# Depthwise convolution shared between VectorE and GpSimd, with VectorE partial sums kept in PSUM and the layer-norm statistics banks rearranged

A Trainium2 kernel in raw Bass, reviewed for correctness before it was run.

## The reference

~~~python
import math
import jax, jax.numpy as jnp
from jax import lax
import numpy as np
D_MODEL = 1024
BATCH = 1
SEQ = 512
DEPTH = 2
N_MIXERS = 2
N_CONV = (DEPTH + 1) // 2
N_ATTN = DEPTH // 2
CONV_WIDTH = 31
N_HEADS = 16
HEAD_DIM = D_MODEL // N_HEADS
BLOCK_Q = 128
PEER_HEADS = 8
PEER_DQ = 256
PEER_DQH = PEER_DQ // 2
N_KEYS = 128
N_EXPERTS = N_KEYS * N_KEYS
PEER_TOPK = 16
PEER_CHUNK = 128
ADA_CHUNKS = 6
EPS = 1e-6
kernel_name = 'hybrid_conv_stickbreak_peer_adaln'
def _rmsnorm(x, g):
    x32 = x.astype(jnp.float32)
    y = x32 * lax.rsqrt(jnp.mean(x32 * x32, axis=-1, keepdims=True) + EPS)
    return y.astype(x.dtype) * g
def _layernorm(x, g, b):
    x32 = x.astype(jnp.float32)
    mu = jnp.mean(x32, axis=-1, keepdims=True)
    var = jnp.mean(jnp.square(x32 - mu), axis=-1, keepdims=True)
    y = (x32 - mu) * lax.rsqrt(var + EPS)
    return y.astype(x.dtype) * g + b
def _conformer_conv(h, w_in, b_in, w_dw, b_dw, ln_g, ln_b, w_out, b_out):
    a, gate = jnp.split(h @ w_in + b_in, 2, axis=-1)
    u = a * jax.nn.sigmoid(gate)
    u = lax.conv_general_dilated(
        u, w_dw[:, None, :], window_strides=(1,),
        padding=[(CONV_WIDTH - 1, 0)],
        dimension_numbers=('NWC', 'WIO', 'NWC'),
        feature_group_count=D_MODEL) + b_dw
    u = jax.nn.silu(_layernorm(u, ln_g, ln_b))
    return u @ w_out + b_out
def _stick_breaking_attention(h, w_qkv, w_o):
    B, S, _ = h.shape
    qkv = (h @ w_qkv).reshape(B, S, 3, N_HEADS, HEAD_DIM)
    q = jnp.transpose(qkv[:, :, 0], (0, 2, 1, 3))
    k = jnp.transpose(qkv[:, :, 1], (0, 2, 1, 3))
    v = jnp.transpose(qkv[:, :, 2], (0, 2, 1, 3))
    scale = 1.0 / math.sqrt(HEAD_DIM)
    outs = []
    for blk in range(S // BLOCK_Q):
        q0 = blk * BLOCK_Q
        kend = q0 + BLOCK_Q
        qb = q[:, :, q0:kend]
        kb = k[:, :, :kend]
        vb = v[:, :, :kend]
        z = jnp.einsum('bhqd,bhkd->bhqk', qb, kb).astype(jnp.float32) * scale
        t_idx = q0 + jnp.arange(BLOCK_Q)[:, None]
        s_idx = jnp.arange(kend)[None, :]
        mask = s_idx < t_idx
        log_beta = jax.nn.log_sigmoid(z)
        log_1m = jnp.where(mask, -jax.nn.softplus(z), 0.0)
        log_w = log_beta + lax.cumsum(log_1m, axis=3, reverse=True) - log_1m
        a = jnp.where(mask, jnp.exp(log_w), 0.0).astype(vb.dtype)
        outs.append(jnp.einsum('bhqk,bhkd->bhqd', a, vb))
    o = jnp.concatenate(outs, axis=2)
    o = jnp.transpose(o, (0, 2, 1, 3)).reshape(B, S, N_HEADS * HEAD_DIM)
    return o @ w_o
def _peer(h, w_q, sub_keys, u_tab, v_tab):
    B, S, D = h.shape
    T = B * S
    hf = h.reshape(T, D)
    q = (hf @ w_q).reshape(T, PEER_HEADS, 2, PEER_DQH)
    s = jnp.einsum('thcd,hcnd->thcn', q, sub_keys).astype(jnp.float32)
    top_s, top_i = lax.top_k(s, PEER_TOPK)
    cand = (top_s[:, :, 0, :, None] + top_s[:, :, 1, None, :]).reshape(
        T, PEER_HEADS, PEER_TOPK * PEER_TOPK)
    best_s, best_c = lax.top_k(cand, PEER_TOPK)
    i1 = jnp.take_along_axis(top_i[:, :, 0], best_c // PEER_TOPK, axis=-1)
    i2 = jnp.take_along_axis(top_i[:, :, 1], best_c % PEER_TOPK, axis=-1)
    experts = i1 * N_KEYS + i2
    gates = jax.nn.softmax(best_s, axis=-1).astype(h.dtype)
    n_chunk = T // PEER_CHUNK
    hk = PEER_HEADS * PEER_TOPK
    xs = hf.reshape(n_chunk, PEER_CHUNK, D)
    es = experts.reshape(n_chunk, PEER_CHUNK, hk)
    gs = gates.reshape(n_chunk, PEER_CHUNK, hk)
    def chunk(args):
        xc, ec, gc = args
        u_sel = u_tab[ec]
        act = jax.nn.gelu(jnp.einsum('tkd,td->tk', u_sel, xc), approximate=False) * gc
        return jnp.einsum('tk,tkd->td', act, v_tab[ec])
    y = lax.map(chunk, (xs, es, gs))
    return y.reshape(B, S, D)
def setup_inputs(seed: int = 0) -> dict:
    key = jax.random.key(seed)
    ks = jax.random.split(key, 24)
    D = D_MODEL
    n = jax.random.normal
    f = jnp.float32
    inv = D ** -0.5
    return {
        'x': n(ks[0], (BATCH, SEQ, D), f),
        'c': n(ks[1], (BATCH, D), f),
        'ada_w': n(ks[2], (DEPTH, D, ADA_CHUNKS * D), f) * (0.5 * inv),
        'ada_b': n(ks[3], (DEPTH, ADA_CHUNKS * D), f) * 0.01,
        'norm_mix_g': 1.0 + 0.02 * n(ks[4], (DEPTH, D), f),
        'norm_ffn_g': 1.0 + 0.02 * n(ks[5], (DEPTH, D), f),
        'cv_w_in': n(ks[6], (N_CONV, D, 2 * D), f) * inv,
        'cv_b_in': n(ks[7], (N_CONV, 2 * D), f) * 0.01,
        'cv_w_dw': n(ks[8], (N_CONV, CONV_WIDTH, D), f) * CONV_WIDTH ** -0.5,
        'cv_b_dw': n(ks[9], (N_CONV, D), f) * 0.01,
        'cv_ln_g': 1.0 + 0.02 * n(ks[10], (N_CONV, D), f),
        'cv_ln_b': n(ks[11], (N_CONV, D), f) * 0.01,
        'cv_w_out': n(ks[12], (N_CONV, D, D), f) * inv,
        'cv_b_out': n(ks[13], (N_CONV, D), f) * 0.01,
        'sb_w_qkv': n(ks[14], (N_ATTN, D, 3 * N_HEADS * HEAD_DIM), f) * inv,
        'sb_w_o': n(ks[15], (N_ATTN, N_HEADS * HEAD_DIM, D), f) * (N_HEADS * HEAD_DIM) ** -0.5,
        'pk_w_q': n(ks[16], (DEPTH, D, PEER_HEADS * PEER_DQ), f) * inv,
        'pk_keys': n(ks[17], (DEPTH, PEER_HEADS, 2, N_KEYS, PEER_DQH), f) * PEER_DQH ** -0.5,
        'pk_u': n(ks[18], (DEPTH, N_EXPERTS, D), f) * inv,
        'pk_v': n(ks[19], (DEPTH, N_EXPERTS, D), f),
        'final_g': 1.0 + 0.02 * n(ks[20], (D,), f),
    }
def reference(x, c, ada_w, ada_b, norm_mix_g, norm_ffn_g, cv_w_in, cv_b_in, cv_w_dw,
              cv_b_dw, cv_ln_g, cv_ln_b, cv_w_out, cv_b_out, sb_w_qkv, sb_w_o,
              pk_w_q, pk_keys, pk_u, pk_v, final_g):
    c_act = jax.nn.silu(c)
    for i in range(DEPTH):
        mod = (c_act @ ada_w[i] + ada_b[i])[:, None, :]
        sh1, sc1, g1, sh2, sc2, g2 = jnp.split(mod, ADA_CHUNKS, axis=-1)
        h = _rmsnorm(x, norm_mix_g[i]) * (1.0 + sc1) + sh1
        j = i // N_MIXERS
        if i % N_MIXERS == 0:
            m = _conformer_conv(h, cv_w_in[j], cv_b_in[j], cv_w_dw[j], cv_b_dw[j],
                                cv_ln_g[j], cv_ln_b[j], cv_w_out[j], cv_b_out[j])
        else:
            m = _stick_breaking_attention(h, sb_w_qkv[j], sb_w_o[j])
        x = x + g1 * m
        h = _rmsnorm(x, norm_ffn_g[i]) * (1.0 + sc2) + sh2
        x = x + g2 * _peer(h, pk_w_q[i], pk_keys[i], pk_u[i], pk_v[i])
    return _rmsnorm(x, final_g)
_drawn_inputs = setup_inputs
def setup_inputs(seed=0):
    import zlib
    import numpy as np
    out = dict(_drawn_inputs(seed))
    spreads = {}
    factors = {'norm_mix_g': 2.736,
     'cv_b_in': 4.221,
     'cv_b_dw': 3.205,
     'cv_ln_g': 2.922,
     'cv_ln_b': 4.126,
     'cv_b_out': 3.014,
     'final_g': 2.939}
    for name, (base, spread) in spreads.items():
        noise = np.random.default_rng([zlib.crc32(name.encode()), seed]).standard_normal(out[name].shape)
        drawn = base * np.exp(spread * noise) if base else spread * noise
        out[name] = __import__('jax').numpy.asarray(drawn.astype(out[name].dtype))
    for name, factor in factors.items():
        out[name] = (out[name] * factor).astype(out[name].dtype)
    return out
~~~

## The kernel before

This version passed the check below.

Parts that the change does not touch are left out, as marked.

~~~python
from contextlib import ExitStack, contextmanager
import concourse.bass as bass
from concourse import mybir
F32 = mybir.dt.float32
I32 = mybir.dt.int32
U32 = mybir.dt.uint32
U16 = mybir.dt.uint16
BF16 = mybir.dt.bfloat16
ALU = mybir.AluOpType
ACT = mybir.ActivationFunctionType
AX = mybir.AxisListType
P = 128
D = 1024
SEQ = 512
DEPTH = 2
KB = D // P
TILES = SEQ // P
HALF = 2 * P
WIDTH = 31
HEADS = 16
HD = D // HEADS
PAIRS = HEADS // 2
PH = 8
NK = 128
TOPK = 16
PICKS = PH * TOPK
MANY, FEW = 4, 4
CAND = MANY * TOPK + (TOPK - MANY) * FEW
assert (MANY + 1) * (FEW + 1) > TOPK
EPS = 1e-6
LOWEST = -3.0e38
NC = 256
CHUNK = KB * NC
UR = 8
VR = 4
BATCH = 8
BATCHES = PICKS // BATCH
ROUNDS = 2
ROUND = NK // ROUNDS
GROUP = 8
GROUPS = HALF // GROUP
SPARE = 2
QUAD = 4
PER_BATCH = NK // (2 * BATCHES)
COLS = {}
# ... lines 46 to 50 left out
N_COLS = _at
ADA_CHUNKS = 6 * D // NC
STRIP = 32
STRIPS = P // STRIP
NOW = 8
QKV = [kind * 4 + j for j in range(4) for kind in range(3)]
AHEAD = (4, 8)
AMID = (5, 9)
REST = [_i for _i in QKV if _i not in AHEAD + AMID]
FIRST = 6
CHAIN = ([("glu", 0, h, i) for h in range(2) for i in range(8)] +
# ... lines 62 to 67 left out
NUMBER = {_c: _n for _n, _c in enumerate(CHAIN)}
LATE, SPARES = 6, 6
BESIDE = ({("glu", 0, 0, _i): [(0, _n) for _n in range(NOW + max(2 * _i - 2, 0), NOW + max(2 * _i, 1))] for _i in range(1, 8)} |
# ... lines 71 to 73 left out
AHEAD_AT = NUMBER["qkv", 1, 1, AHEAD[0]]
ADA = [_a for _c in CHAIN for _a in BESIDE.get(_c, ())]
OF_ADA = {_a: _n for _n, _a in enumerate(ADA)}
SH1, SC1, G1, SH2, SC2, G2 = range(0, ADA_CHUNKS, D // NC)
class Steps:
# ... lines 79 to 82 left out
    def __call__(self, instruction):
# ... lines 84 to 86 left out
        self.engine.wait_ge(self.sem, self.count)
    def behind(self, instruction):
        instruction.then_inc(self.sem, 1)
        self.engine.wait_ge(self.sem, self.count)
        self.count = self.count + 1
        self.static += 1
    def free(self, instruction):
        instruction.then_inc(self.sem, 1)
        self.count = self.count + 1
        self.static += 1
    def settle(self):
        self.engine.wait_ge(self.sem, self.count)
    @contextmanager
# ... lines 100 to 107 left out
def build(nc, a, out):
    with ExitStack() as ctx:
        def sb(name, shape, dt=F32):
            return ctx.enter_context(nc.sbuf_tensor(name, shape, dt))
        def ps(name):
            return ctx.enter_context(nc.psum_tensor(name, [P, 512], F32))
        def sem(name):
            return ctx.enter_context(nc.semaphore(name))
# ... lines 116 to 186 left out
        PAST = WIDTH - 1
        LONG = PAST + SEQ
        u_t = region[:, 0:KB * LONG].rearrange("p (k t) -> p k t", k=KB)
        c_ts = [region[:, 4336 + i * 2048:6384 + i * 2048].rearrange("p (k t) -> p k t", k=KB) for i in range(2)]
        ln_rstd = region[:, 8432:8688]
        b_out_row = region[0:1, 8704:9728]
        c_sq = region[:, 12800:14848].rearrange("p (k t) -> p k t", k=KB)
        final_row = h_rows[:, 0, :]
        rank_room = [region[:, 10240:12288], u_rows[:, 2:4, :].rearrange("p r n -> p (r n)")]
        chosen_of = [r[:, 1024:1536].bitcast(BF16).rearrange("p (k n) -> p k n", k=TOPK) for r in rank_room]
        gates_0 = region[:, SPARE * HALF:].rearrange("p (i t) -> p i t", t=HALF)
        gates_1 = region[:, 0:ROUND * HALF].rearrange("p (q i r) -> p q i r", i=ROUND, r=QUAD)
        out_e = [ps(f"out_e{i}") for i in range(4)]
        acc = [ps("acc0"), ps("acc1")]
        mid = [ps("mid0"), ps("mid1")]
        turned = [acc[0], acc[1], mid[1]]
        UNITS = 2 * HEADS
        AFTER = FIRST
        PROJECTED = ((0, 1), (2,), (3, 4), (5,), (6, 7), (8,), (), ())
        def keys_seen(tt):
            return (2 + tt + 1) * P
        first_banks = [mid, [acc[1], out_e[3]]]
        first_turned = [out_e[2:4], acc]
        mean, var = out_e[1][:, 0:HALF], out_e[2][:, 0:HALF]
        mean_part, var_part = out_e[1][:, HALF:2 * HALF], out_e[2][:, HALF:2 * HALF]
        def col(name, i=None, n=1):
            at, size = COLS[name]
            return cols[:, at:at + size] if i is None else cols[:, i + at:i + at + n]
        cols_in, b_out_in, final_in, keys_in = map(sem, ("cols_in", "b_out_in", "final_in", "keys_in"))
        x_in = [sem(f"x_in{h}") for h in range(2)]
        consts_ready = sem("consts_ready")
        weights_in = [sem(f"weights_in{i}") for i in range(2)]
        bias_in = sem("bias_in")
        now_in = [sem(f"now_in{i}") for i in range(NOW)]
        now_used = sem("now_used")
        ada_in = [sem(f"ada_in{i}") for i in range(2)]
        late_in = [sem(f"late_in{i}") for i in range(2)]
        late_used = sem("late_used")
        spare_in = [sem(f"spare_in{i}") for i in range(SPARES)]
        acc_full, acc_free, ada_used = sem("acc_full"), sem("acc_free"), sem("ada_used")
        c_silu_ready, c_pad_ready, strips_ready, ada_full, ada_ready, cols_full, rows_full, mod_ready, rows_ready, back_full = map(
            sem, ("c_silu_ready", "c_pad_ready", "strips_ready", "ada_full", "ada_ready", "cols_full", "rows_full", "mod_ready",
                  "rows_ready", "back_full"))
        root_ready, rstd_ready, xn_ready, xn_t_full, h_t_ready, h_rows_ready = map(
            sem, ("root_ready", "rstd_ready", "xn_ready", "xn_t_full", "h_t_ready", "h_rows_ready"))
        conv_ready, mean_full, centred, squared, var_full, dev_ready, normed, silu_ready = map(
            sem, ("conv_ready", "mean_full", "centred", "squared", "var_full", "dev_ready", "normed", "silu_ready"))
        scores_full, scores_ready = map(sem, ("scores_full", "scores_ready"))
        found, looked_up, best_ready, exp_ready, picks_ready = map(
            sem, ("found", "looked_up", "best_ready", "exp_ready", "picks_ready"))
        masked = sem("masked")
        part_full, part_ready = sem("part_full"), sem("part_ready")
        iota_ready = sem("iota_ready")
        z_full, sigs_ready, a_ready, a_t_full, a_t_ready, o_full, o_ready = map(
            sem, ("z_full", "sigs_ready", "a_ready", "a_t_full", "a_t_ready", "o_full", "o_ready"))
        u_in = [sem(f"u_in{i}") for i in range(UR)]
        v_in = [sem(f"v_in{i}") for i in range(VR)]
        u_used, v_used = sem("u_used"), sem("v_used")
        dots_ready, gelu_ready, acts_ready, x_dense, x_gather = map(
            sem, ("dots_ready", "gelu_ready", "acts_ready", "x_dense", "x_gather"))
        utab_in = [sem(f"utab_in{i}") for i in range(2)]
        vtab_in = [sem(f"vtab_in{i}") for i in range(2)]
        picks_t_full, picks_t_ready, hots_ready, hots_marked, hots_weighed, gates_full, gates_ready = map(
            sem, ("picks_t_full", "picks_t_ready", "hots_ready", "hots_marked", "hots_weighed", "gates_full", "gates_ready"))
        e_dots_full, e_gelu_ready, e_act_ready, vtab_used = map(
            sem, ("e_dots_full", "e_gelu_ready", "e_act_ready", "vtab_used"))
        act_steps, dve_steps, pool_steps = sem("act_steps"), sem("dve_steps"), sem("pool_steps")
# ... lines 254 to 256 left out
        LAST = (2, 3, 0, 1)
        CREDIT = 2
        U_CREDIT, V_CREDIT = BATCH, BATCH
        def full(stage, l, h, i):
            return NUMBER[stage, l, h, i] + 1
        def free(stage, l, h, i):
            return CREDIT + NUMBER[stage, l, h, i] + 1
        def half_no(l, h):
# ... lines 265 to 269 left out
        N_NORMS = 4 * 2 * DEPTH
        PK = {(l, h): half_no(l, h) * 8 for l in range(DEPTH) for h in range(2)}
# ... lines 272 to 276 left out
        def _(sp):
            sp.dma_start(cols[:, :], a["cols"]).then_inc(cols_in, 16)
            src = {("ada", 0): a["ada0"], ("ada", 1): a["ada1"], ("glu", 0): a["w_in"], ("out", 0): a["w_out"],
                   ("pk", 0): a["pk0"], ("qkv", 1): a["w_qkv"], ("out", 1): a["w_o"], ("pk", 1): a["pk1"]}
# ... lines 281 to 300 left out
            def tables(l):
# ... lines 302 to 306 left out
                for s in range(2):
                    if l == 0:
                        sp.wait_ge(late_used, LATE - 1 + s)
                    else:
                        sp.wait_ge(acc_full, len(CHAIN) - 1 + (len(CHAIN) + s) % 2)
                    u_in_(s, s)
                    v_in_(s, s)
# ... lines 314 to 337 left out
            for i in range(NOW):
                sp.dma_start(now[i], a["ada0"][i, :, :]).then_inc(now_in[i], 16)
                if i == 1:
                    sp.dma_start(ada_bias[:, :], a["ada_b"][0, :].rearrange("(i n) -> i n", n=NC)).then_inc(bias_in, 16)
# ... lines 342 to 370 left out
        def _(pool):
            steps = Steps(pool, pool_steps, pool_waits_met)
            steps(nc.gpsimd.memset(ident[:, :], 0.0))
            steps(nc.gpsimd.affine_select(out=ident[:, :], in_=ident[:, :], compare_op=ALU.not_equal, fill=1.0,
# ... lines 375 to 382 left out
            steps(nc.gpsimd.iota(iota_keys[:, :], pattern=[[1, NK]], base=0, channel_multiplier=0,
                                 allow_small_or_imprecise_dtypes=True))
            nc.gpsimd.memset(eps_col[:, :], EPS).then_inc(consts_ready, 1)
            pool.sem_inc(u_used, U_CREDIT)
            pool.sem_inc(v_used, V_CREDIT)
            def stage_indices(q, b, par, dst):
                steps(nc.gpsimd.tensor_copy(idx_now[:, dst, par, :], pick_idx[:, q % 2, bass.ds(b * BATCH, BATCH)]))
            def u_row(q, b, par, r):
                pool.wait_ge(u_used, (b + q * BATCHES) * BATCH + (r + 1 + U_CREDIT - UR))
                steps.apart()
                nc.gpsimd.indirect_dma_start(u_rows[:, r, :], None, a["pk_u"], bass.IndirectOffsetOnAxis(
                    ap=idx_now[:, 0, par, r:r + 1], axis=0)).then_inc(u_in[r], 16)
            def v_row(q, b, par, r):
                pool.wait_ge(v_used, (b + q * BATCHES) * BATCH + (r + 1 + V_CREDIT - VR))
                steps.apart()
                nc.gpsimd.indirect_dma_start(v_rows[:, r % VR, :], None, a["pk_v"], bass.IndirectOffsetOnAxis(
                    ap=idx_now[:, 1, par, r:r + 1], axis=0)).then_inc(v_in[r % VR], 16)
            def indices(q, b, par, dst):
                pool.wait_ge(*((u_used, (b + q * BATCHES) * BATCH + (1 + U_CREDIT - BATCH)) if dst == 0 else
                               (v_used, (b + q * BATCHES) * BATCH + (1 + V_CREDIT - BATCH))))
                steps.apart()
                stage_indices(q, b, par, dst)
            def both(q, b, par, after):
                indices(q, b, par, 1)
                if after:
                    indices(*after, 1 - par, 0)
                for r in range(BATCH):
                    if after:
                        u_row(*after, 1 - par, r)
                    v_row(q, b, par, r)
            def number_places(l):
                if l:
                    pool.wait_ge(v_used, 2 * l * PICKS + V_CREDIT)
                nc.gpsimd.iota(iota_places, pattern=[[1, TOPK], [0, 4 * TOPK]], base=0, channel_multiplier=0,
                               allow_small_or_imprecise_dtypes=True).then_inc(iota_ready, 1)
            def look_up(l, h, head):
                number = PK[l, h] + head
                tt_op, ts_op, copy = nc.gpsimd.tensor_tensor, nc.gpsimd.tensor_scalar, nc.gpsimd.tensor_copy
                chosen = chosen_of[h]
                here = slice(head * TOPK, (head + 1) * TOPK)
                pool.wait_ge(found, number + 1)
                steps(copy(top_f[:, :, :, :], top_i[:, number % 3]))
                for tc in range(4):
                    lists = chosen[:, :, tc * TOPK:(tc + 1) * TOPK]
                    steps.free(tt_op(lists, lists, top_f[:, tc // 2, tc % 2, :].unsqueeze(2).to_broadcast([P, TOPK, TOPK]), ALU.mult))
                steps.settle()
                left = TOPK
                while left > 2:
                    left //= 2
                    steps(tt_op(chosen[:, 0:left], chosen[:, 0:left], chosen[:, left:2 * left], ALU.add))
                steps(tt_op(best_of[:, :, :, :].rearrange("p t c i -> p (t c i)"), chosen[:, 0], chosen[:, 1], ALU.add))
                if h:
                    steps(ts_op(pre_idx[:, :, :], best_of[:, :, 0, :], float(NK), float(l * NK * NK), ALU.mult, ALU.add))
                    last = tt_op(pick_idx[:, :, here], pre_idx[:, :, :], best_of[:, :, 1, :], ALU.add)
                else:
                    last = copy(pick_key[:, :, :, here], best_of[:, :, :, :])
                last.then_inc(looked_up, 1)
                pool.wait_ge(looked_up, number + 1)
            def mask_past(pair):
                for e in range(2):
                    for tt in range(2):
                        pool.wait_ge(sigs_ready, UNITS + 4 * pair + 2 * e + tt + 1)
                        n = keys_seen(tt)
                        for rows, fill in ((stay_of, 1.0), (beta_of, 0.0)):
                            own = rows[pair % 2][:, e, tt, n - P:n]
                            last = nc.gpsimd.affine_select(out=own, in_=own, compare_op=ALU.is_gt, fill=fill, base=0,
                                                           pattern=[[-1, P]], channel_multiplier=1)
                        last.then_inc(masked, 1)
            for q in range(2 * DEPTH):
                if q % 2 == 0:
                    l = q // 2
                    number_places(l)
                    for h in range(2):
                        for head in range(PH):
                            if (l, h, head) == (1, 0, AFTER):
                                for pair in range(PAIRS):
                                    mask_past(pair)
                            look_up(l, h, head)
                    pool.wait_ge(scores_full, PK[l, 1] + 8)
                    indices(q, 0, 0, 0) if q else stage_indices(q, 0, 0, 0)
                    for r in range(BATCH):
                        u_row(q, 0, 0, r)
                with steps.loop(BATCHES // 2 - 1, 4) as i:
                    for par in range(2):
                        both(q, i * 2 + par, par, (q, i * 2 + (par + 1)))
                both(q, BATCHES - 2, 0, (q, BATCHES - 1))
                both(q, BATCHES - 1, 1, (q + 1, 0) if q % 2 == 0 else None)
        @block.tensor
        def _(pe):
# ... lines 472 to 476 left out
            def chunk_in(stage, l, h, i):
                n, m = NUMBER[stage, l, h, i], NUMBER[stage, l, h, i]
                pe.wait_ge(weights_in[n % 2], 16 * (n // 2 + 1))
                pe.wait_ge(acc_free, m + 1)
                return weights[:, n % 2, :], acc[m % 2]
            def by_token(stage, l, h, i, lhs, bias=None):
                w, to = chunk_in(stage, l, h, i)
                if bias is not None:
# ... lines 485 to 491 left out
            def by_channel(stage, l, h, i):
# ... lines 493 to 497 left out
                last.then_inc(acc_full, 1)
            def norm(l, h, which, between=None):
                for tt in range(2):
                    n = norm_no(l, h, which, tt)
# ... lines 502 to 544 left out
                last.then_inc(cols_full, 1)
            def spread_rows(l, halves, banks):
                if l and halves[0] == 0:
                    pe.wait_ge(x_dense, 2 * l)
                    pe.wait_ge(x_gather, l)
                for i in halves:
                    if i >= len(banks):
                        pe.wait_ge(rows_ready, 4 * l + i - len(banks) + 1)
                    for c in range(2):
                        row = (G1, G2)[i // 2] + i % 2 * 2 + c
                        last = nc.tensor.matmul(banks[i % len(banks)][:, c * NC:(c + 1) * NC],
                                                strips[:, row:row + 1].to_broadcast([P, P]), ada_rows[:, :], start=True, stop=True)
                    last.then_inc(rows_full, 1)
            def means(h, pairs):
                for i in pairs:
                    pe.wait_ge(conv_ready, h * (KB // 2) + i + 1)
                    for k in (2 * i, 2 * i + 1):
                        last = in_strip(mean_part, c_ts[h], k)
                if i == KB // 2 - 1:
                    last.then_inc(part_full, 1)
            def in_strip(to, blocks, k):
                at = k % STRIPS * STRIP
                return nc.tensor.matmul(to[at:at + STRIP, :], ones_mean[:, 0:STRIP], blocks[:, k, :], start=k < STRIPS,
                                        stop=k >= KB - STRIPS, tile_position=(0, at))
            def variance(h):
                for k in range(KB):
                    if k % (KB // 2) == 0:
                        pe.wait_ge(squared, 2 * h + k // (KB // 2) + 1)
                    last = in_strip(var_part, c_sq, k)
                last.then_inc(part_full, 1)
            def strips_summed(h, to, full, n):
                pe.wait_ge(part_ready, 2 * h + n + 1)
                nc.tensor.matmul(to, strips[:, 0:1].to_broadcast([P, P]), ln_rstd, start=True, stop=True).then_inc(full, 1)
            def mean_sum(h):
                strips_summed(h, mean, mean_full, 0)
            def variance_sum(h):
                strips_summed(h, var, var_full, 1)
            def conv_out(h, i):
# ... lines 583 to 590 left out
                by_token("out", 0, h, i, lhs, b_out_row)
            def score(l, h, i, bank=None):
                n = i + PK[l, h]
                to = mid[i % 2] if bank is None else bank
                pe.wait_ge(acc_free, free("pk", l, h, i))
                pe.wait_ge(scores_ready, n + 1)
                for tt in range(2):
# ... lines 598 to 632 left out
            def first_attention():
                def logits(pair):
                    if pair % 2 == 0:
                        pe.wait_ge(acc_free, free("qkv", 1, 0, 4 + pair // 2))
                    if pair:
                        pe.wait_ge(sigs_ready, 4 * pair)
# ... lines 639 to 655 left out
                def pair_out(pair):
                    if pair % 2 == 0:
                        pe.wait_ge(acc_free, free("qkv", 1, 0, 8 + pair // 2))
                    pe.wait_ge(a_t_ready, 4 * pair + 4)
                    if pair >= 2:
# ... lines 661 to 680 left out
            def second_attention():
                pe.wait_ge(acc_free, free("qkv", 1, 1, QKV[-1]))
                def logits(pair):
                    if pair:
# ... lines 685 to 803 left out
            for i in range(NOW):
                pe.wait_ge(now_in[i], 16)
                ada_chunk(i, now[i], out_e[0], i == 0).then_inc(now_used, 1)
                if i >= NOW - 2:
                    first_turn(i - (NOW - 2))
# ... lines 809 to 885 left out
        def _(act):
            steps = Steps(act, act_steps, None)
            act.wait_ge(consts_ready, 1)
            act.wait_ge(cols_in, 16)
            nc.scalar.activation(c_act[:, :], col("c"), ACT.Silu).then_inc(c_silu_ready, 1)
            def roots(h, t, ready=lambda tt: None):
                for tt in range(2):
                    ready(tt)
# ... lines 894 to 897 left out
            def squares(l, h, which):
                if which:
                    act.wait_ge(acc_free, free("out", l, h, 3))
                elif l == 0:
                    act.wait_ge(x_in[h], 16)
                    if h:
                        act.wait_ge(xn_t_full, 4)
                elif h:
                    act.wait_ge(x_gather, l)
                roots(h, 2 * h, (lambda tt: act.wait_ge(x_dense, 2 * l - 1 + tt)) if l and not (which or h) else lambda tt: None)
            def norm(l, h, which, between=None, query=None, scores_of=None):
                act.wait_ge(mod_ready, 3 if l else 1 + which)
                act.wait_ge(rstd_ready, norm_no(l, h, which, 0) // 2 + 1)
# ... lines 911 to 930 left out
            def spread_rows(l, halves, banks):
                rows = [g1_row, g2_row]
                for i in halves:
                    act.wait_ge(rows_full, 4 * l + i + 1)
                    nc.scalar.activation(rows[i // 2][:, i % 2 * 512:(i % 2 + 1) * 512], banks[i % len(banks)][:, :], ACT.Copy
                                         ).then_inc(rows_ready, 1)
            def glu(h, i):
                m = NUMBER["glu", 0, h, i]
                act.wait_ge(acc_full, full("glu", 0, h, i))
                nc.scalar.activation(c_ts[h][:, i, :], acc[m % 2][:, HALF:2 * HALF], ACT.Sigmoid, bias=col("b_in", KB + i))
                nc.scalar.activation(u_t[:, i, PAST + h * HALF:PAST + (h + 1) * HALF], acc[m % 2][:, 0:HALF], ACT.Identity,
                                     bias=col("b_in", i)).then_inc(acc_free, 1)
            def take_part(h, n, part):
                act.wait_ge(part_full, 2 * h + n + 1)
                nc.scalar.activation(ln_rstd, part, ACT.Copy).then_inc(part_ready, 1)
            def square_dev(h):
                for n, blocks in enumerate(quarters):
                    act.wait_ge(centred, 2 * h + n + 1)
                    nc.scalar.activation(c_sq[:, blocks, :], c_ts[h][:, blocks, :], ACT.Square).then_inc(squared, 1)
            def deviation(h):
                act.wait_ge(var_full, h + 1)
                nc.scalar.activation(ln_rstd, var, ACT.Sqrt, bias=eps_col[:, :]).then_inc(dev_ready, 1)
            def silu(h):
                for n, blocks in enumerate(quarters):
# ... lines 955 to 959 left out
            def take(h, j, kind):
# ... lines 961 to 964 left out
                to = (q_t[:, 2 * j:2 * j + 2, :], keys_t[:, 2 * j:2 * j + 2, h * HALF:(h + 1) * HALF],
                      values[:, 2 * h:2 * h + 2, j * NC:(j + 1) * NC])[kind]
                nc.scalar.activation(to, two, ACT.Copy).then_inc(acc_free, 1)
            def first_attention():
                def sigmoids(pair):
# ... lines 970 to 1029 left out
            def take_q(l, h, i):
                act.wait_ge(acc_full, full("pk", l, h, i))
                nc.scalar.activation(qs[:, i % 2, :], acc[NUMBER["pk", l, h, i] % 2][:, :], ACT.Copy).then_inc(acc_free, 1)
            def take_scores(l, h, i, bank=None):
                act.wait_ge(scores_full, PK[l, h] + i + 1)
                nc.scalar.activation(scores[h][:, :, i * (2 * NK):(i + 1) * (2 * NK)],
# ... lines 1036 to 1064 left out
            def peer(l):
# ... lines 1066 to 1098 left out
                for g in range(ROUNDS):
                    q = 2 * l + g
                    def blocks(b):
                        for n in range(PER_BATCH):
                            act.wait_ge(e_dots_full, b * PER_BATCH + (dense_no(l, g) + n + 1))
# ... lines 1104 to 1202 left out
        def _(dve):
# ... lines 1204 to 1206 left out
            dve.wait_ge(consts_ready, 1)
            dve.wait_ge(cols_in, 16)
            def reciprocal_root(l, h, which):
                dve.wait_ge(root_ready, norm_no(l, h, which, 0) // 2 + 1)
                nc.vector.reciprocal(rstd[:, h, :], root[:, h, :]).then_inc(rstd_ready, 1)
            def spread_columns(part):
                dve.wait_ge(cols_full, part + 1)
                columns = (mid[0], mid[1], acc[1])[part][:, 0:2 * ADA_CHUNKS].rearrange("p (c m k) -> p m k c", c=2, m=6)
                norms = ((0, 0, "g_mix"), (2, 3, "g_ffn"))[part:part + 1] or ((0, 0, "g_mix"), (2, 3, "g_ffn"))
                for to, m, _ in norms:
                    for r in range(2):
                        steps(nc.vector.tensor_copy(mod_cols[:, to + r, :].rearrange("p (k c) -> p k c", c=2), columns[:, m + r]))
                for to, _, g in norms:
                    last = stt_op(out=mod_cols[:, to + 1, :], in0=mod_cols[:, to + 1, :], scalar=1.0,
                                  in1=col(g, part // 2 * KB, KB), op0=ALU.add, op1=ALU.mult)
                last.then_inc(mod_ready, 1)
            def residual(l, h, i):
                m = NUMBER["out", l, h, i]
                dve.wait_ge(acc_full, full("out", l, h, i))
                dve.wait_ge(acc_free, free("out", l, h, i) - 1)
                at = slice(i * NC, (i + 1) * NC)
                both = y_tmp[:, :].rearrange("p (t n) -> p t n", t=2)
                steps(tt_op(both, acc[m % 2][:, :].rearrange("p (t n) -> p t n", t=2),
                            g1_row[:, at].unsqueeze(1).to_broadcast([P, 2, NC]), ALU.mult))
                to = x[:, 2 * h:2 * h + 2, at]
                tt_op(to, to, both, ALU.add).then_inc(acc_free, 1)
                dve.wait_ge(acc_free, free("out", l, h, i))
            def conv(h, i, taps):
                if taps[0] == 0:
                    for k in (2 * i, 2 * i + 1):
                        dve.wait_ge(acc_free, free("glu", 0, h, k))
                    now = u_t[:, 2 * i:2 * i + 2, PAST + h * HALF:PAST + (h + 1) * HALF]
                    steps(tt_op(now, now, c_ts[h][:, 2 * i:2 * i + 2, :], ALU.mult))
                for j in taps:
                    for k in (2 * i, 2 * i + 1):
                        to = c_ts[h][:, k, :]
                        seen = u_t[:, k, h * HALF + j:h * HALF + j + HALF]
                        tap = col("w_dw", k * WIDTH + j)
                        if j == 0:
                            steps.behind(ts_op(to, seen, tap, col("b_dw", k), ALU.mult, ALU.add))
                        else:
                            steps.behind(stt_op(out=to, in0=seen, scalar=tap, in1=to, op0=ALU.mult, op1=ALU.add))
                steps.settle()
                if taps[-1] == WIDTH - 1:
                    dve.sem_inc(conv_ready, 1)
            wide = [P, KB // 2, HALF]
            def centre(h):
                dve.wait_ge(mean_full, h + 1)
                for blocks in quarters:
                    tt_op(c_ts[h][:, blocks, :], c_ts[h][:, blocks, :], mean.unsqueeze(1).to_broadcast(wide), ALU.subtract
                          ).then_inc(centred, 1)
            def normalise(h):
                dve.wait_ge(dev_ready, h + 1)
                steps(nc.vector.reciprocal(ln_rstd, ln_rstd))
                for blocks in quarters:
                    tt_op(c_ts[h][:, blocks, :], c_ts[h][:, blocks, :], ln_rstd.unsqueeze(1).to_broadcast(wide), ALU.mult
                          ).then_inc(normed, 1)
            def attention(h):
                def head_weights(head, par, e):
# ... lines 1266 to 1279 left out
                    for tt, n in enumerate(keys):
                        if tt:
                            steps.settle()
                        tt_op(beta[:, e, tt, 0:n - 1], beta[:, e, tt, 0:n - 1], stay[:, e, tt, 1:n], ALU.mult).then_inc(a_ready, 1)
                with steps.loop(PAIRS // 2, 8 if h else 24) as i:
                    for par in range(2):
# ... lines 1286 to 1296 left out
            def choose(h, number):
# ... lines 1298 to 1301 left out
                steps.behind(tt_op(chosen_of[h], place_i[:, :, :, :].rearrange("p t c i -> p (t c i)").unsqueeze(1)
                                   .to_broadcast([P, TOPK, 4 * TOPK]), iota_places, ALU.is_equal))
            def rank(l, h, head, between=None, marked=False):
                mark = None if marked or not head else 0 if head == PH - 1 else 1
                number = PK[l, h] + head
# ... lines 1307 to 1310 left out
                eights = [slice(head * TOPK + 8 * i, head * TOPK + 8 * i + 8) for i in range(2)]
                def both_apart(step, *at):
                    for tt in range(2):
                        steps.apart()
# ... lines 1315 to 1386 left out
            def weigh(q, b):
                dve.wait_ge(gelu_ready, b + (q * BATCHES + 1))
                at = bass.ds(b * BATCH, BATCH)
                tt_op(acts[:, at], acts[:, at], pick_gate[:, 1, q % 2, at], ALU.mult).then_inc(acts_ready, 1)
                dve.wait_ge(acts_ready, b + (q * BATCHES + 1))
            def v_add(q, b, r):
# ... lines 1393 to 1395 left out
                stt_op(out=y[:, :], in0=v_rows[:, r % VR, :], scalar=acts[:, bass.ds(b * BATCH + r, 1)], in1=y[:, :],
                       op0=ALU.mult, op1=ALU.add).then_inc(v_used, 1)
            def add_gather(g, c):
                half = slice(c * 512, (c + 1) * 512)
                steps(tt_op(y_tmp[:, :], y[:, half], g2_row[:, half], ALU.mult))
                steps(tt_op(x[:, 2 + g, half], x[:, 2 + g, half], y_tmp[:, :], ALU.add))
            def peer(l):
# ... lines 1403 to 1414 left out
                def first_hots(i, s):
# ... lines 1416 to 1424 left out
                    mine = hot1[:, s, 0:GROUP // 2, :]
                    tt_op(mine, mine, pick_t[:, 2, own].unsqueeze(2).to_broadcast(half), ALU.mult).then_inc(hots_ready, 1)
                dve.wait_ge(h_rows_ready, 2 * l + 2)
                pairs = GROUPS // 2 // BATCH
# ... lines 1429 to 1436 left out
                for g in range(ROUNDS):
                    q = 2 * l + g
                    steps(nc.vector.memset(y[:, :], 0.0))
                    dve.wait_ge(gates_ready, (l * ROUNDS + g + 1) * GROUPS + CREDIT)
                    def four(b, after, between=None):
                        weigh(q, b)
                        for n in range(PER_BATCH):
# ... lines 1444 to 1449 left out
                            dve.wait_ge(e_gelu_ready, b * PER_BATCH + (dense_no(l, g) + n + 1))
                            tt_op(e_now, e_now, gate, ALU.mult).then_inc(e_act_ready, 1)
                            if g == 0 and n % 2 == 0:
                                hots(b, n // 2)
# ... lines 1454 to 1474 left out
            def scale_last(n, t):
                dve.wait_ge(last_root_ready, n + 1)
                steps(nc.vector.reciprocal(rstd[:, t // 2, t % 2:t % 2 + 1], root[:, t // 2, t % 2:t % 2 + 1]))
                stt_op(out=x[:, t, :], in0=x[:, t, :], scalar=rstd[:, t // 2, t % 2:t % 2 + 1], in1=final_row, op0=ALU.mult,
                       op1=ALU.mult).then_inc(out_ready, 1)
            def add_dense(l, tt):
                dve.wait_ge(*((vtab_used, (l + 1) * NK) if tt else (v_half, l + 1)))
                for c in range(2):
                    steps.behind(tt_op(y_tmps[:, c, :], out_e[2 * tt + c][:, :], g2_row[:, c * 512:(c + 1) * 512], ALU.mult))
                for c in range(2):
                    half = slice(c * 512, (c + 1) * 512)
                    steps.behind(tt_op(x[:, tt, half], x[:, tt, half], y_tmps[:, c, :], ALU.add))
                steps.settle()
                dve.sem_inc(x_dense, 1)
            dve.wait_ge(c_silu_ready, 1)
            steps(nc.vector.memset(c_pad[:, :, :], 0.0))
            nc.vector.tensor_copy(c_pad[:, :, STRIP - 1:STRIP], c_act[:, :].unsqueeze(2)).then_inc(c_pad_ready, 1)
            nc.vector.tensor_reduce(strips[:, :], ident[:, :].rearrange("p (j m) -> p m j", j=STRIPS), axis=AX.X, op=ALU.add
                                    ).then_inc(strips_ready, 1)
            reciprocal_root(0, 0, 0)
            steps(nc.vector.memset(u_t[:, :, 0:PAST], 0.0))
            spread_columns(0)
            dve.wait_ge(mod_ready, 1)
            dve.wait_ge(xn_t_full, 4)
            for k in range(KB):
                last = ts_op(h_t[:, k, P:2 * P], first_turned[1][k // 4][:, k % 4 * P:(k % 4 + 1) * P], mod_cols[:, 1, k:k + 1],
                             mod_cols[:, 0, k:k + 1], ALU.mult, ALU.add)
            last.then_inc(h_t_ready, 1)
            reciprocal_root(0, 1, 0)
            every = range(WIDTH)
            conv(0, 0, every)
            conv(0, 1, every)
            conv(0, 2, every)
            conv(0, 3, every)
            conv(1, 0, range(0, 15))
            spread_columns(1)
            centre(0)
            conv(1, 0, range(15, WIDTH))
            normalise(0)
            conv(1, 1, range(0, 20))
            residual(0, 0, 0)
            conv(1, 1, range(20, WIDTH))
            residual(0, 0, 1)
            conv(1, 2, range(0, 10))
            residual(0, 0, 2)
            conv(1, 2, range(10, 20))
            residual(0, 0, 3)
            conv(1, 2, range(20, 25))
            reciprocal_root(0, 0, 1)
            conv(1, 2, range(25, WIDTH))
            conv(1, 3, every)
            rank(0, 0, 0)
            centre(1)
            rank(0, 0, 1)
            rank(0, 0, 2)
            normalise(1)
            rank(0, 0, 3)
            rank(0, 0, 4, lambda: residual(0, 1, 0))
            rank(0, 0, 5, lambda: residual(0, 1, 1))
            residual(0, 1, 2)
            residual(0, 1, 3)
            reciprocal_root(0, 1, 1)
            rank(0, 0, 6)
            rank(0, 0, 7)
            less_best(0, 0)
            for head in range(PH):
# ... lines 1541 to 1575 left out
def kernel(**inputs):
# ... lines 1577 to 1603 left out
    for name, array in arrays.items():
        array = np.ascontiguousarray(array)
        feeds[f"in_{name}"] = array
        aps[name] = nc.dram_tensor(f"in_{name}", array.shape, mybir.dt.from_np(array.dtype), kind="ExternalInput").ap()
    out = nc.dram_tensor("out", (SEQ, D), F32, kind="ExternalOutput").ap()
# ... lines 1609 to 1612 left out
~~~

## The change

The 31-tap depthwise convolution of layer 0 ran entirely on VectorE. This version gives four of its sixteen channel blocks to GpSimd (`POOL_BLOCKS`), which multiplies and adds in separate steps through three rotating product buffers. VectorE keeps its running sums in the two halves of PSUM bank `out_e[2]`, so each tap reads only one SBUF tensor and does not compete with GpSimd for the shared port. To free that bank, mean and variance share `out_e[1]`, and the VectorE schedule is reordered around the shorter convolution.

~~~diff
--- before.py
+++ after.py
@@ -206,10 +206,13 @@
         def keys_seen(tt):
             return (2 + tt + 1) * P
         first_banks = [mid, [acc[1], out_e[3]]]
         first_turned = [out_e[2:4], acc]
-        mean, var = out_e[1][:, 0:HALF], out_e[2][:, 0:HALF]
-        mean_part, var_part = out_e[1][:, HALF:2 * HALF], out_e[2][:, HALF:2 * HALF]
+        mean = var = out_e[1][:, 0:HALF]
+        mean_part = var_part = out_e[1][:, HALF:2 * HALF]
+        sum_of = [out_e[2][:, i * HALF:(i + 1) * HALF] for i in range(2)]
+        products = [region[:, at:at + HALF] for at in (9728, 9984, 12288)]
+        POOL_BLOCKS = ((0, 3), (1, 0), (1, 1), (1, 2))
         def col(name, i=None, n=1):
             at, size = COLS[name]
             return cols[:, at:at + size] if i is None else cols[:, i + at:i + at + n]
         cols_in, b_out_in, final_in, keys_in = map(sem, ("cols_in", "b_out_in", "final_in", "keys_in"))
@@ -234,8 +237,9 @@
         scores_full, scores_ready = map(sem, ("scores_full", "scores_ready"))
         found, looked_up, best_ready, exp_ready, picks_ready = map(
             sem, ("found", "looked_up", "best_ready", "exp_ready", "picks_ready"))
         masked = sem("masked")
+        pad_ready, pool_conv_ready = sem("pad_ready"), sem("pool_conv_ready")
         part_full, part_ready = sem("part_full"), sem("part_ready")
         iota_ready = sem("iota_ready")
         z_full, sigs_ready, a_ready, a_t_full, a_t_ready, o_full, o_ready = map(
             sem, ("z_full", "sigs_ready", "a_ready", "a_t_full", "a_t_ready", "o_full", "o_ready"))
@@ -414,8 +418,30 @@
                 if l:
                     pool.wait_ge(v_used, 2 * l * PICKS + V_CREDIT)
                 nc.gpsimd.iota(iota_places, pattern=[[1, TOPK], [0, 4 * TOPK]], base=0, channel_multiplier=0,
                                allow_small_or_imprecise_dtypes=True).then_inc(iota_ready, 1)
+            def convolve(n):
+                h, k = POOL_BLOCKS[n]
+                pool.wait_ge(acc_free, free("glu", 0, h, k))
+                if h:
+                    pool.wait_ge(conv_ready, k // 2 + 1)
+                to = c_ts[h][:, k, :]
+                now = u_t[:, k, PAST + h * HALF:PAST + (h + 1) * HALF]
+                def product(j):
+                    steps.behind(nc.gpsimd.tensor_scalar(products[j % 3], u_t[:, k, h * HALF + j:h * HALF + j + HALF],
+                                                         col("w_dw", k * WIDTH + j), None, ALU.mult))
+                steps(nc.gpsimd.tensor_tensor(now, now, to, ALU.mult))
+                steps.behind(nc.gpsimd.tensor_scalar(to, u_t[:, k, h * HALF:h * HALF + HALF], col("w_dw", k * WIDTH),
+                                                     col("b_dw", k), ALU.mult, ALU.add))
+                product(1)
+                for j in range(1, WIDTH):
+                    if j + 1 < WIDTH:
+                        product(j + 1)
+                    else:
+                        steps.settle()
+                    steps.behind(nc.gpsimd.tensor_tensor(to, to, products[j % 3], ALU.add))
+                steps.settle()
+                pool.sem_inc(pool_conv_ready, 1)
             def look_up(l, h, head):
                 number = PK[l, h] + head
                 tt_op, ts_op, copy = nc.gpsimd.tensor_tensor, nc.gpsimd.tensor_scalar, nc.gpsimd.tensor_copy
                 chosen = chosen_of[h]
@@ -447,8 +473,12 @@
                             own = rows[pair % 2][:, e, tt, n - P:n]
                             last = nc.gpsimd.affine_select(out=own, in_=own, compare_op=ALU.is_gt, fill=fill, base=0,
                                                            pattern=[[-1, P]], channel_multiplier=1)
                         last.then_inc(masked, 1)
+            pool.wait_ge(pad_ready, 1)
+            pool.wait_ge(cols_in, 16)
+            for n in range(len(POOL_BLOCKS)):
+                convolve(n)
             for q in range(2 * DEPTH):
                 if q % 2 == 0:
                     l = q // 2
                     number_places(l)
@@ -556,9 +586,15 @@
                                                 strips[:, row:row + 1].to_broadcast([P, P]), ada_rows[:, :], start=True, stop=True)
                     last.then_inc(rows_full, 1)
             def means(h, pairs):
                 for i in pairs:
-                    pe.wait_ge(conv_ready, h * (KB // 2) + i + 1)
+                    if h + i:
+                        pe.wait_ge(conv_ready, h * (KB // 2) + i + 1 - h)
+                    else:
+                        pe.wait_ge(conv_ready, 1)
+                    mine = [n for n, (half, k) in enumerate(POOL_BLOCKS) if half == h and k // 2 == i]
+                    if mine:
+                        pe.wait_ge(pool_conv_ready, mine[-1] + 1)
                     for k in (2 * i, 2 * i + 1):
                         last = in_strip(mean_part, c_ts[h], k)
                 if i == KB // 2 - 1:
                     last.then_inc(part_full, 1)
@@ -1230,23 +1266,30 @@
                             g1_row[:, at].unsqueeze(1).to_broadcast([P, 2, NC]), ALU.mult))
                 to = x[:, 2 * h:2 * h + 2, at]
                 tt_op(to, to, both, ALU.add).then_inc(acc_free, 1)
                 dve.wait_ge(acc_free, free("out", l, h, i))
-            def conv(h, i, taps):
+            def conv(h, blocks, taps):
                 if taps[0] == 0:
-                    for k in (2 * i, 2 * i + 1):
+                    for k in blocks:
                         dve.wait_ge(acc_free, free("glu", 0, h, k))
-                    now = u_t[:, 2 * i:2 * i + 2, PAST + h * HALF:PAST + (h + 1) * HALF]
-                    steps(tt_op(now, now, c_ts[h][:, 2 * i:2 * i + 2, :], ALU.mult))
+                        if (0, k) in POOL_BLOCKS:
+                            dve.wait_ge(pool_conv_ready, POOL_BLOCKS.index((0, k)) + 1)
+                    both = slice(blocks[0], blocks[-1] + 1)
+                    now = u_t[:, both, PAST + h * HALF:PAST + (h + 1) * HALF]
+                    steps(tt_op(now, now, c_ts[h][:, both, :], ALU.mult))
                 for j in taps:
-                    for k in (2 * i, 2 * i + 1):
-                        to = c_ts[h][:, k, :]
+                    for k in blocks:
+                        to = c_ts[h][:, k, :] if j == WIDTH - 1 else sum_of[k % 2]
                         seen = u_t[:, k, h * HALF + j:h * HALF + j + HALF]
                         tap = col("w_dw", k * WIDTH + j)
                         if j == 0:
-                            steps.behind(ts_op(to, seen, tap, col("b_dw", k), ALU.mult, ALU.add))
+                            step = ts_op(to, seen, tap, col("b_dw", k), ALU.mult, ALU.add)
                         else:
-                            steps.behind(stt_op(out=to, in0=seen, scalar=tap, in1=to, op0=ALU.mult, op1=ALU.add))
+                            step = stt_op(out=to, in0=seen, scalar=tap, in1=sum_of[k % 2], op0=ALU.mult, op1=ALU.add)
+                        if len(blocks) > 1:
+                            steps.behind(step)
+                        else:
+                            steps(step)
                 steps.settle()
                 if taps[-1] == WIDTH - 1:
                     dve.sem_inc(conv_ready, 1)
             wide = [P, KB // 2, HALF]
@@ -1491,9 +1534,10 @@
             nc.vector.tensor_copy(c_pad[:, :, STRIP - 1:STRIP], c_act[:, :].unsqueeze(2)).then_inc(c_pad_ready, 1)
             nc.vector.tensor_reduce(strips[:, :], ident[:, :].rearrange("p (j m) -> p m j", j=STRIPS), axis=AX.X, op=ALU.add
                                     ).then_inc(strips_ready, 1)
             reciprocal_root(0, 0, 0)
-            steps(nc.vector.memset(u_t[:, :, 0:PAST], 0.0))
+            nc.vector.memset(u_t[:, :, 0:PAST], 0.0).then_inc(pad_ready, 1)
+            dve.wait_ge(pad_ready, 1)
             spread_columns(0)
             dve.wait_ge(mod_ready, 1)
             dve.wait_ge(xn_t_full, 4)
             for k in range(KB):
@@ -1501,29 +1545,27 @@
                              mod_cols[:, 0, k:k + 1], ALU.mult, ALU.add)
             last.then_inc(h_t_ready, 1)
             reciprocal_root(0, 1, 0)
             every = range(WIDTH)
-            conv(0, 0, every)
-            conv(0, 1, every)
-            conv(0, 2, every)
-            conv(0, 3, every)
-            conv(1, 0, range(0, 15))
+            conv(0, (0, 1), every)
+            conv(0, (2,), every)
+            conv(0, (4, 5), every)
+            conv(0, (6, 7), every)
+            conv(1, (3,), every)
             spread_columns(1)
             centre(0)
-            conv(1, 0, range(15, WIDTH))
+            conv(1, (4, 5), range(0, 15))
             normalise(0)
-            conv(1, 1, range(0, 20))
+            conv(1, (4, 5), range(15, WIDTH))
+            conv(1, (6, 7), range(0, 4))
             residual(0, 0, 0)
-            conv(1, 1, range(20, WIDTH))
+            conv(1, (6, 7), range(4, 14))
             residual(0, 0, 1)
-            conv(1, 2, range(0, 10))
+            conv(1, (6, 7), range(14, 24))
             residual(0, 0, 2)
-            conv(1, 2, range(10, 20))
+            conv(1, (6, 7), range(24, WIDTH))
             residual(0, 0, 3)
-            conv(1, 2, range(20, 25))
             reciprocal_root(0, 0, 1)
-            conv(1, 2, range(25, WIDTH))
-            conv(1, 3, every)
             rank(0, 0, 0)
             centre(1)
             rank(0, 0, 1)
             rank(0, 0, 2)
~~~

## The check

The check is the build for the chip, then a run in the instruction-level simulator with its race detector on. The run must end, and the outputs must be finite and agree with the reference within bounds. The ways it can end:

A. it passes
B. a data race: two accesses to the same memory (SBUF, PSUM or DRAM) that nothing orders, a PSUM bank conflict among them
C. a semaphore race: a wait that different increments can meet, or an increment or clear that is not ordered with a wait and can change what the wait sees
D. deadlock or hang: instructions wait on each other for ever, whether the build finds the cycle, the simulator stops, or the run times out
E. NaN or inf turns up in an output or on the way
F. wrong values: finite, but they differ from the reference by more than the check allows
G. a read of memory that was never written or still holds another tile's data, or an access out of bounds
H. the build refuses the kernel: no space, an operand or instruction that the hardware rules do not allow, or a check of the builder such as low-precision accumulation
I. the chip stops the program with an error

## The review, before the run

**GpSimd block pipeline.** `behind` issues an instruction and then waits for everything before it. After `product(j + 1)` is issued, add j-1 is complete. After add j is issued, product j+1 is complete.
- `products[(j+1) % 3]` was last read by add j-2, which has finished. Three buffers are enough.
- Add j finds `products[j % 3]` and `to` complete.
- The last tap calls `steps.settle()` before and after the add, and only then does `pool.sem_inc(pool_conv_ready, 1)`. Safe.

**Product buffers.** They cover region columns 9728–10240 and 12288–12544. `b_out_row` ends at 9728, `rank_room[0]` spans 10240–12288 and `c_sq` starts at 12800. There is no overlap with these three.

**Input rows `u_t`.**
- Half 1 reads the last 30 columns of half 0. GpSimd blocks (1,0) and (1,1) wait for `conv_ready` 1, and (1,2) waits for 2. These match `conv(0, (0, 1))` and `conv(0, (2,))`.
- VectorE `conv(1, (3,))` waits for `pool_conv_ready` 1, which is block (0,3).
- Half 0 reads up to column 286, where half 1's own writes begin.
- The zero pad is ordered by `pad_ready`.

**Counts.** `conv_ready` now reaches 7 instead of 8. The `means` waits are 1, 2, 3, 4 for half 0 and 4, 5, 6, 7 for half 1. The extra `pool_conv_ready` waits are 1 for (0,3), 3 for (1,0) and (1,1), and 4 for (1,2). All match.

**Deadlock.** GpSimd needs the GLU, `pad_ready` and early `conv_ready` values. VectorE itself waits directly only for `pool_conv_ready` 1. `number_places` runs later than before, but the convolution does not depend on ranking. No cycle is visible.

**`sum_of` in `out_e[2]`.** Tap 0 writes before any read, and each instruction has at most one PSUM input. The interleaved calls, `normalise` and `residual`, do not write the sum, and block parity selects the half. The first norm's transposes finish before GLU can start. The banks passed to `spread_rows` are not shown, so that remains a small doubt.

**`ln_rstd`.** `take_part(1, 0)` needs `conv_ready` 7, which VectorE raises after `normalise(0)`. Safe.

**Statistics bank `out_e[1]`: least trusted.** `mean = var = out_e[1][:, 0:HALF]` and `mean_part = var_part = out_e[1][:, HALF:2 * HALF]` put everything in one bank. The order for one half is:
1. VectorE `centre` reads `mean` for the first four blocks and raises `centred`. It then starts the next four, reading `mean` again.
2. ScalarE squares the first four and raises `squared` to 2h+1.
3. TensorE `variance` runs `pe.wait_ge(squared, 2 * h + k // (KB // 2) + 1)`. For k = 0..3 that is only 2h+1, and it writes `var_part`.

Step 3 is ordered after the first `centre` instruction, but nothing orders it against the second. TensorE may write columns 256–511 of `out_e[1]` while VectorE reads columns 0–255 of the same bank and partitions.

Before the change `var_part` was in `out_e[2]`, so this early start was harmless. The Trainium skill's PSUM page says a TensorE write and a VectorE access to one bank and quadrant collide even at disjoint columns.

The times are close. The second `centre` instruction streams 1024 fp32 elements at 0.96 GHz, a little over 1.1 µs. The square streams 1024 elements at 1.2 GHz, about 1 µs plus signalling. With `mean` and `var_part` in one bank, only an ordering edge would make this safe.

The full `var` write is safe because k ≥ 4 needs `squared` 2h+2, hence both `centre` instructions. The start flags do not cut an accumulation group within one half.

A related place is `means(1, ...)`, which now writes the bank that ScalarE's `deviation(0)` reads. It is safe if it follows `conv_out(0, ...)` in the hidden TensorE order.

**Numerics.** Sums stay fp32, and a separate multiply and add changes at most rounding.

Chances: A 0.36, B 0.50, C 0.02, D 0.03, E 0.01, F 0.03, G 0.01, H 0.03, I 0.01.

Forecast: B

## The result

The version failed with a data race.

~~~text
PsumBankConflict: PSUM bank conflict (core 0): PE WRITE(out_e1) and the earlier DVE READ(out_e1) both use PSUM bank 1, partitions 0-31, and nothing orders them: the earlier instruction is DVE instruction #275 and engine PE is only synchronized with DVE instructions through #274. Two engines may not access one 2048-byte PSUM bank within the same 32-partition quadrant at the same time, reads included and whether or not their bytes overlap (here partitions 0-127 on DVE and 0-31 on PE): the bank is one single-ported RAM per partition and the hardware does not arbitrate. On trn2 the NEFF runs to completion and NRT reports TRAINIUM_NC_ERROR_TYPE_PSUM_COLLISION (NRT_EXEC_COMPLETED_WITH_ERR, code 1004), a colliding read can return corrupted data and a colliding Activation or DVE write is mostly dropped; measured for every pairing of a PE write, an Activation read or write and a DVE read or write in one block, clean across quadrants and across banks. Order the two with a semaphore wait, or put them on different banks. (neuron-cc's scheduler fences such pairs, in a pass concourse does not run; Tile serializes the accesses to each PSUM bank.)
Prior Instruction I-9255 : DVE TensorTensor out=[dt.float32@region_set+5360:[[16896, 128], [1, 1024]]] in=[dt.float32@region_set+5360:[[16896, 128], [1, 1024]], dt.float32@out_e1_set:[[512, 128], [0, 4], [1, 256]]] op=AluOpType.subtract  update:S[centred]++1
Current Instruction I-4203 :  PE Matmult wait:S[squared]>=1 out=[dt.float32@out_e1_set+256:[[512, 32], [1, 256]]] in=[dt.float32@region_set+12800:[[16896, 128], [1, 256]], dt.float32@ones_mean_set:[[128, 128], [1, 32]]] start_tensor_calc=True stop_tensor_calc=False tile_size=(128, 32) tile_position=(0, 0) 
~~~

## The repair

A later version passed the same check. Against the failing version:

~~~diff
--- before.py
+++ after.py
@@ -597,18 +597,19 @@
                     for k in (2 * i, 2 * i + 1):
                         last = in_strip(mean_part, c_ts[h], k)
                 if i == KB // 2 - 1:
                     last.then_inc(part_full, 1)
             def in_strip(to, blocks, k):
                 at = k % STRIPS * STRIP
                 return nc.tensor.matmul(to[at:at + STRIP, :], ones_mean[:, 0:STRIP], blocks[:, k, :], start=k < STRIPS,
                                         stop=k >= KB - STRIPS, tile_position=(0, at))
             def variance(h):
+                pe.wait_ge(centred, 2 * h + 2)
                 for k in range(KB):
                     if k % (KB // 2) == 0:
                         pe.wait_ge(squared, 2 * h + k // (KB // 2) + 1)
                     last = in_strip(var_part, c_sq, k)
                 last.then_inc(part_full, 1)
             def strips_summed(h, to, full, n):
                 pe.wait_ge(part_ready, 2 * h + n + 1)
                 nc.tensor.matmul(to, strips[:, 0:1].to_broadcast([P, P]), ln_rstd, start=True, stop=True).then_inc(full, 1)
             def mean_sum(h):
~~~

## Why

**The fault.** The change puts the layer-norm statistics in one PSUM bank:

`mean = var = out_e[1][:, 0:HALF]`
`mean_part = var_part = out_e[1][:, HALF:2 * HALF]`

Before it, `var` and `var_part` were in `out_e[2]`. `centre` read `mean` in one bank while `variance` wrote `var_part` in another, so the two needed no order. The code that runs them was left as it was, but it now needs one.

**Order of events for half 0.**
1. VectorE's `centre(0)` issues two subtractions, one for each entry of `quarters`. `wide` makes each one four blocks wide. Both read `mean`, and each increments `centred` by 1.
2. After the first, ScalarE passes `act.wait_ge(centred, 2 * h + n + 1)` with n = 0, squares those blocks and raises `squared` to 1.
3. TensorE's `variance(0)` waits `2 * h + k // (KB // 2) + 1`, which is 1 for k = 0, and writes `var_part`.

TensorE therefore learns, through ScalarE, that the first subtraction is done. Nothing has told it by then that the second one is.

**The message matches this exactly.** The VectorE instruction writes `region` from 5360. `c_ts[0]` starts at 4336, and 4 blocks of 256 columns bring that to 5360, so this is the second subtraction of `centre(0)`. It reads `out_e1` from column 0, four times 256, which is `mean` broadcast.

The TensorE instruction waits for `squared` >= 1, reads `region` at 12800, the start of `c_sq`, and writes `out_e1` at 256 on 32 partitions. That is `in_strip(var_part, c_sq, 0)`. TensorE is "only synchronized with DVE instructions through #274", one short of the second subtraction, #275. The columns do not overlap, but the bank and the quadrant are the same.

**The repair.** The only line added is `pe.wait_ge(centred, 2 * h + 2)` at the head of `variance`. Each half adds 2 to `centred`, so the wait is for 2 in half 0 and 4 in half 1, and neither value is reached before the second subtraction of that half has completed. Every strip matmul of `variance` comes behind the wait.

This is a real cure: it adds the missing order, and the same line covers `centre(1)` against `variance(1)`. It cannot close a cycle, because `variance` already needed the first subtraction, through `squared`, and `centre` has no wait between the first and the second. Its price is that the first variance matmuls no longer start while the second subtraction runs.

The other lines in the repair's hunk are context. The repair leaves the GpSimd blocks, the sums in `out_e[2]`, the new waits in `means` and the reordered VectorE schedule alone, and the whole passed. None of them caused this fault.

**Not settled.** The message names only half 0. That half 1 had the same gap follows from the code as printed; no message shows it. Nor does any run show whether the two accesses would meet in time on a chip.

## On a chip

Yes, it could do harm: the Trainium skill's PSUM page reports that a TensorE write and a VectorE read of one bank and quadrant, overlapping in time, raise a collision error and can give the reader wrong data even at disjoint columns, so some centred values could be wrong. It needs real overlap, and the square that delays TensorE takes about as long as the second subtraction, so how often it would strike is not shown.

## The review in hindsight

The review was right, and it named the two instructions that the tool later reported. The deciding step was to list who touches `out_e[1]` once the four names share it, and then to put a number on the wait in `variance`: for k = 0..3 it is 2h+1, which follows only the first `centre` instruction. It then compared by bank and not by column, and it noted that the old `var_part` in `out_e[2]` had made the early start harmless.

One flaw is real. After finding that nothing orders the pair, the review estimated durations ("The times are close"), and although it added that only an ordering edge would make this safe, it left A at 0.36. The detector goes by ordering, as the message's "nothing orders them" shows, so the estimate bears on harm on a chip and not on the check. The missing edge alone supported a higher chance for B.

Two other doubts it raised, `means(1, ...)` against `deviation(0)` and the banks passed to `spread_rows`, stayed open because they turn on code that was left out. The repaired version passed without touching either.

## What to carry to other kernels

When a change moves a PSUM buffer into a bank that already holds another, list every reader and writer of that whole bank again, because disjoint columns do not keep two engines apart. A consumer that waits for the first part of a split producer is not ordered by that wait against the later parts, so check what the later parts still read or write in the banks it touches. Follow the order through the exact semaphore value waited for, including edges that pass through a third engine, and do not let close timings stand in for a wait.
